# Two-token-tile hybrid decoder: attention, state-space branch, gated feed-forward, layer by layer

A Trainium2 kernel in raw Bass, and a series of changes to it. Each change is traced through the code, then its result is given.

The kernel runs `DEPTH` layers over 256 tokens, streaming the weight matrices, all but the dt columns of `w_in`, as pairs of 128-row tiles through a ring of `RING = 4` slots. The sync queue loads a pair into `raw`, ScalarE copies it to a float32r high part, VectorE subtracts to get the low part, and TensorE accumulates three products per tile into PSUM banks 0 to 3. Banks 4 to 7 serve the transposes, the state-space scan and the attention scores, interleaved with the weight pairs at fixed values of `p`. Ordering between engines is explicit: each stage raises a semaphore and its consumers wait for a count, with `lo_split` and `pair_used` running `RING` ahead of the pairs done. The residual stays in `xr` and is stored after the last layer.

## The inputs

The reference program's inputs, by name, type and shape:

~~~text
x: float32 [1, 256, 2048]
attn_norm_w: float32 [2, 2048]
w_in: float32 [2, 2048, 4624]
q_norm_w: float32 [2, 64]
k_norm_w: float32 [2, 64]
sinks: float32 [2, 16]
conv_w: float32 [2, 4, 2048]
conv_b: float32 [2, 2048]
dt_bias: float32 [2, 16]
a_log: float32 [2, 16]
d_skip: float32 [2, 16]
ssm_norm_w: float32 [2, 1024]
w_out: float32 [2, 2048, 2048]
ffn_norm_w: float32 [2, 2048]
w_gate: float32 [2, 2048, 5632]
w_up: float32 [2, 2048, 5632]
w_down: float32 [2, 5632, 2048]
~~~

## The kernel

This version passes the check below. Parts that the changes do not touch are left out, as marked.

~~~python
import math
from contextlib import ExitStack
import concourse.bass as bass
from concourse import mybir
ALU = mybir.AluOpType
ACT = mybir.ActivationFunctionType
F32 = mybir.dt.float32
F32R = mybir.dt.float32r
BF16 = mybir.dt.bfloat16
AX_X = mybir.AxisListType.X
P = 128
N = 512
HEAD = 64
Q_PER_KV = 4
CONV_W = 4
EPS = 1e-6
NEG = -1.0e30
RING = 4
WARM = 12
LEAD = 3
B_, C_ = 2, 3
def hybrid_decoder(nc, x, attn_norm_w, w_in, q_norm_w, k_norm_w, sinks, conv_w, conv_b, dt_bias, a_log,
                   d_skip, ssm_norm_w, w_out, ffn_norm_w, w_gate, w_up, w_down, out):
    DEPTH, D, _ = w_in.shape
    T = x.shape[1] // P
    TOK = T * P
    KT = D // P
    HQ = sinks.shape[1]
    HKV = HQ // Q_PER_KV
    HS = dt_bias.shape[1]
    GROUPS = 4
    HPG = HS // GROUPS
    GW = HPG * HEAD
    FF = w_gate.shape[2]
    FCH = FF // N
    DCH = D // N
    CT = N // P
    PPG = KT // 2
    assert T == 2 and KT == 16 and HQ == 16 and HS == 16 and FF == FCH * N and PPG % RING == 0
    KV_COL = HQ * HEAD
    Z_COL = KV_COL + 2 * HKV * HEAD
    XBC_COL = Z_COL + HS * HEAD
    DT_COL = XBC_COL + conv_b.shape[1]
    IN_COLS = [XBC_COL + N * j for j in range(4)] + [KV_COL, 0, N, Z_COL, Z_COL + N]
    G_IN = len(IN_COLS)
    OUT_ROWS = [0, 2, 4, 8, 10, 6, 12, 14]
    P_OUT = G_IN * PPG
    P_FF = P_OUT + DCH * PPG
    FT = FF // P
    PER_FF = 2 * PPG
    P_DOWN = P_FF + FCH * PER_FF
    DOWN = FT // 2
    PAIRS = P_DOWN + DCH * DOWN
    ALL = DEPTH * PAIRS
    GROUPS_ALL = G_IN + DCH + 2 * FCH + DCH
    def weights_stationary(p):
        return P_FF <= p < P_DOWN
    def bank_of(layer, idx):
        return 2 * ((layer * GROUPS_ALL + idx) % 2)
    def in_bank(layer, g):
        return bank_of(layer, g)
    def out_bank(layer, n):
        return bank_of(layer, G_IN + n)
    def gate_bank(layer, c):
        return bank_of(layer, G_IN + DCH + 2 * c)
    def up_bank(layer, c):
        return bank_of(layer, G_IN + DCH + 2 * c + 1)
    def down_bank(layer, n):
        return bank_of(layer, G_IN + DCH + 2 * FCH + n)
    V_ATTN, V_FFN, V_SSM, V_CB, V_CW = 0, KT, 2 * KT, 2 * KT + 8, 2 * KT + 8 + 16
    V_Q = V_CW + CONV_W * 16
    V_K = V_Q + 1
    VROWS = V_K + 1
    SLOPES = [float(2.0 ** (-8.0 * (h + 1) / HQ)) for h in range(HQ)]
    ctx = ExitStack()
    with ctx:
        def sb(name, shape, dt=F32, align=32):
            return ctx.enter_context(nc.sbuf_tensor(name, shape, dt, align_bytes=align))
        def sem(name):
            return ctx.enter_context(nc.semaphore(name))
        ps = ctx.enter_context(nc.psum_tensor("ps", [P, 8, N], F32))
        dta_ = nc.alloc_sbuf_tensor_at("dta", [P, T, HS], F32, offset=16512)
        dt = nc.alloc_sbuf_tensor_at("dt", [P, T, HS], F32, offset=16512 + 128)
        ncum = nc.alloc_sbuf_tensor_at("ncum", [P, T, HS], F32, offset=16512 + 256)
        raw = sb("raw", [P, RING, 2, N], F32, 512)
        w_hi = sb("w_hi", [P, RING, 2, N], F32R, 512)
        sb("w_hi_gap", [P, P])
        w_lo = sb("w_lo", [P, RING, 2, N], F32R, 512)
        sb("w_lo_gap", [P, P])
        at_w, w_size = 33280, RING * 2 * N * 4 + P * 4
        w_hi_s = nc.alloc_sbuf_tensor_at("w_hi_s", [P, RING, 2, N], F32R, offset=at_w + 64)
        w_lo_s = nc.alloc_sbuf_tensor_at("w_lo_s", [P, RING, 2, N], F32R, offset=at_w + w_size + 64)
        def split_buffers(p):
            return (w_hi_s, w_lo_s) if weights_stationary(p) else (w_hi, w_lo)
        xr = sb("xr", [P, T, D], F32, 128)
        h_hi = sb("h_hi", [P, KT, TOK], F32R, 128)
        h_lo = sb("h_lo", [P, KT, TOK], F32R, 128)
        stage = sb("stage", [P, 2, T, N])
        ident = sb("ident", [P, P])
        identb = sb("identb", [P, P], BF16)
        tri = sb("tri", [P, P])
        maskb = sb("maskb", [P, HPG, P], BF16)
        dist = sb("dist", [P, 3 * P])
        MEANS = [D, HEAD, GW]
# ... lines 105 to 129 left out
        PIECE = 32
# ... lines 131 to 140 left out
        TILE = TOK * 4
# ... lines 142 to 149 left out
        def under(name, shape):
            size = 4 * math.prod(shape[1:])
            for at, end in free.items():
                if at + size <= end:
                    placed[name] = at
                    del free[at]
                    free[at + size] = end
                    return nc.alloc_sbuf_tensor_at(name, shape, F32, offset=at)
            raise ValueError(name)
# ... lines 159 to 209 left out
            def __init__(self, eng, s):
                self.eng, self.s, self.n = eng, s, 0
            def done(self, ins):
                self.n += 1
                ins.then_inc(self.s, 1)
                self.eng.wait_ge(self.s, self.n)
        def load_x(eng, n):
            cols = slice(n * N, (n + 1) * N)
            eng.dma_start(xr[:, :, cols], x[0, :, cols].rearrange("(t p) d -> p t d", p=P)).then_inc(x_landed[n], 16)
        block = ctx.enter_context(nc.Block())
        @block.sync
        def _(sp):
            load_x(sp, 0)
            def load_pair(slot, pair, source):
                sp.wait_ge(lo_split, pair + 1)
                sp.dma_start(raw[:, slot, :, :], source.rearrange("o (k p) n -> p (o k) n", p=P)) \
                    .then_inc(raw_landed[slot], 16)
            def load_rows(layer):
# ... lines 228 to 235 left out
                for at, src in ((V_Q, q_norm_w), (V_K, k_norm_w)):
                    sp.dma_start(vrows[at:at + 1, :].rearrange("o (w d) -> o w d", w=2),
                                 src[one, :].unsqueeze(1).broadcast_to([1, 2, HEAD])).then_inc(rows_landed, 16)
            def store(n):
                sp.wait_ge(down_added, (DEPTH - 1) * DCH + n + 1)
                sp.dma_start(out[0, :, n * N:(n + 1) * N].rearrange("(t p) d -> p t d", p=P),
                             xr[:, :, n * N:(n + 1) * N]).then_inc(stored, 16)
# ... lines 243 to 267 left out
        def _(pool):
            own = Steps(pool, pool_step)
            def once(ins, n=[0]):
                n[0] += 1
                ins.then_inc(set_up, 1)
                pool.wait_ge(set_up, n[0])
# ... lines 274 to 307 left out
            for layer in range(DEPTH):
                one = slice(layer, layer + 1)
                for dst, src in ((dtb, dt_bias), (alog, a_log), (dskip, d_skip), (sink, sinks)):
                    pool.dma_start(dst[:, :], src[one, :].partition_broadcast(P)).then_inc(params_landed, 16)
                pool.dma_start(wdt[:, :, :], w_in[one, :, DT_COL:DT_COL + HS].rearrange("o (k p) n -> p (o k) n", p=P)) \
                    .then_inc(params_landed, 16)
                def power(out_, v, total, n, done):
                    def const(i):
                        c = numbers[:, i:i + 1]
                        return c.broadcast_to([P, v.shape[1]]) if len(v.shape) == 2 else \
                            c.unsqueeze(2).broadcast_to([P, v.shape[1], v.shape[2]])
                    own.done(pool.tensor_tensor(v, total, const(MEANS.index(n)), ALU.mult))
                    own.done(pool.tensor_tensor(v, v, const(3), ALU.add))
                    done(pool.tensor_tensor(out_, v, const(4), ALU.pow))
# ... lines 322 to 343 left out
                    def spread(v):
                        return v.unsqueeze(2).broadcast_to([P, HPG, HEAD])
                    def heads(v):
                        return v.rearrange("p (h d) -> p h d", d=HEAD)
# ... lines 348 to 385 left out
        def _(pe):
            def products(slot, pair, rows, bank, lhs_hi, lhs_lo, first, last):
                pe.wait_ge(lo_split, pair + (1 + RING))
                for k in range(2):
                    for lhs, w in ((lhs_hi, w_hi), (lhs_lo, w_hi), (lhs_hi, w_lo)):
                        for t in range(T):
                            done = nc.tensor.matmul(ps[:, bank + t, :], lhs[:, rows + k, t * P:(t + 1) * P],
                                                    w[:, slot, k, :],
                                                    start=(first and k == 0 and w is w_hi and lhs is lhs_hi),
                                                    stop=(last and k == 1 and w is w_lo))
                done.then_inc(pair_used, 1)
            def turned(bank, tiles, s, parts=1):
                for i, (at, src) in enumerate(tiles):
                    done = nc.tensor.transpose(ps[0:src.shape[1], bank + at // N, at % N:at % N + src.shape[0]],
                                               src, ident[0:src.shape[0], 0:src.shape[0]])
                    if (i + 1) % (len(tiles) // parts) == 0:
                        done.then_inc(s, 1)
            def chunk_tiles(v, n=CT):
                return [(m * TOK + t * P, v(t)[:, m * P:(m + 1) * P]) for m in range(n) for t in range(T)]
# ... lines 405 to 414 left out
            def conv_in(layer, j):
                pe.wait_ge(act_evac, layer * G_IN + (j + 1))
                if j:
                    pe.wait_ge(tok_ready, layer * 3 + j)
                else:
                    pe.wait_ge(h_lo_ready, layer * 16 + 8)
                turned(4, chunk_tiles(lambda t: stage[:, j % 2, t, :]), ch_psum)
            def conv_out(layer, j):
                pe.wait_ge(silu_ready, layer * 4 + (j + 1))
                if j == B_:
                    tiles = [(g * P, bt[:, g, 0:P]) for g in range(GROUPS)]
                else:
                    tiles = [(t * N + m * P, acc[:, m, t * P:(t + 1) * P]) for t in range(T) for m in range(CT)]
                turned(4, tiles, tok_psum)
            def dt_products(layer):
                pe.wait_ge(wdt_lo_ready, layer + 1)
                for k in range(KT):
                    for h in (h_hi, h_lo):
                        done = nc.tensor.matmul(ps[:, 6, 0:TOK], wdt_s[:, k * 2 * HS:k * 2 * HS + P], h[:, k, :],
                                                start=(k == 0 and h is h_hi), stop=(k == KT - 1 and h is h_lo))
                done.then_inc(dt_psum, 1)
            def turn_dt(layer):
                pe.wait_ge(dtT_ready, layer + 1)
                turned(7, [(t * P, dtT[:, t * P:(t + 1) * P]) for t in range(T)], dt_turned)
            def cumulate(layer):
                pe.wait_ge(const_ready, 1)
                pe.wait_ge(dta_ready, layer * 2 + 2)
                for t in range(T):
                    nc.tensor.matmul(ps[:, 6, t * HS:(t + 1) * HS], tri[:, :], dta_[:, t, :], start=True, stop=True)
                nc.tensor.matmul(ps[:, 6, 2 * HS:3 * HS], tri[:, P - 1:P].broadcast_to([P, P]), dta_[:, 0, :], start=True, stop=True) \
                    .then_inc(cum_psum, 1)
            def turn_cum(layer):
                pe.wait_ge(cpart_ready, layer + 1)
                for t in range(T):
                    last = nc.tensor.matmul(ps[:, 7, t * P:(t + 1) * P],
                                            cpart[:, t, :, :].rearrange("p a h -> p (a h)"), identb[:, :],
                                            start=True, stop=True)
                last.then_inc(cumT_psum, 1)
            def scan_a(layer, u):
# ... lines 454 to 463 left out
                for k in range(HPG):
                    h = g * HPG + k
                    nc.tensor.matmul(ps[:, 6, k * P:(k + 1) * P], pick[:, h:h + 1].broadcast_to([P, P]),
                                     cumT[:, c * P:(c + 1) * P], start=False, stop=(k == HPG - 1), skip_group_check=True)
                cols = slice(c * P, (c + 1) * P)
                nc.tensor.matmul(ps[:, 7, 0:P], bt[:, g, cols], ctm[:, g, cols], start=True, stop=True) \
                    .then_inc(seg_psum, 1)
            def scan_b(layer, u):
# ... lines 472 to 474 left out
                for k in range(HPG):
                    nc.tensor.matmul(ps[:, 7, 2 * P + k * HEAD:2 * P + (k + 1) * HEAD], decay[:, u % 2, k, :],
                                     xdt[:, u % 2, k * HEAD:(k + 1) * HEAD], start=True, stop=True)
                if c == 0:
                    if g == 0:
                        pe.wait_ge(tok_ready, layer * 3 + 3)
                    last = nc.tensor.matmul(ps[:, 6, 0:GW], btok[:, g, :], xde[:, :], start=True, stop=True)
                else:
                    pe.wait_ge(state_ready, layer * 4 + (g + 1))
                    last = nc.tensor.matmul(ps[:, 6, 0:GW], ctm[:, g, P:2 * P], state[:, :], start=True, stop=True)
                last.then_inc(y_psum, 1)
            def turn_qk(layer, k):
                pe.wait_ge(qk_scaled, layer * 3 + (k + 1))
                if k == 2:
                    pe.wait_ge(sc_ready, layer * 8 + 2)
                elif k == 1:
                    pe.wait_ge(qkT_ready, layer * 3 + 1)
                if k == 0:
                    tiles = chunk_tiles(lambda t: acc[:, 2 * t:2 * t + 2, :].rearrange("p a c -> p (a c)"))
                else:
                    tiles = chunk_tiles(lambda t: stage[:, k % 2, t, :])
                turned(6 if k == 2 else 4, tiles, qkT_psum)
            def scores(layer, a):
                pe.wait_ge(qkT_ready, layer * 3 + (2 if a < 2 else 3))
                if a == 0:
                    pe.wait_ge(y_ready, layer * 8 + 8)
                else:
                    pe.wait_ge(sc_ready, layer * 8 + a)
                for half in range(2):
                    rows, j = slice(half * HEAD, (half + 1) * HEAD), 2 * a // Q_PER_KV
                    nc.tensor.matmul(ps[:, 6 + half, 0:P], qT[rows, a, 0:P], kT[rows, j, 0:P], start=True, stop=True)
                    last = nc.tensor.matmul(ps[:, 6 + half, P:3 * P], qT[rows, a, P:2 * P], kT[rows, j, :],
                                            start=True, stop=True)
                last.then_inc(sc_psum, 1)
            def turn_p(layer, a):
                pe.wait_ge(p_scaled, layer * 8 + (a + 1))
                if a == 7:
                    pe.wait_ge(mg_lo, layer * 4 + 2)
                elif a:
                    pe.wait_ge(ma_lo, layer * 8 + a)
                turned(4, [(half * N + i * P, sc[:, a % 2, half, i * P:(i + 1) * P])
                           for half in range(2) for i in range(3)], pT_psum)
            def weigh_v(layer, a):
                pe.wait_ge(pT_act, layer * 8 + (a + 1))
                pe.wait_ge(pT_dve, layer * 8 + (a + 1))
                j = 2 * a // Q_PER_KV
                for keys in range(T):
                    for half in range(2):
                        last = nc.tensor.matmul(ps[half * HEAD:(half + 1) * HEAD, 4, keys * P:TOK], vtok[:, keys, j, :],
                                                pT[:, half, keys * TOK:TOK + keys * P], start=(keys == 0),
                                                stop=(keys == T - 1))
                last.then_inc(pv_psum, 1)
            def turn_g(layer, z):
                pe.wait_ge(g_normed, layer * 4 + 2 * (z + 1))
                if z == 0:
                    pe.wait_ge(ma_lo, layer * 8 + 7)
                else:
                    pe.wait_ge(ma_lo, layer * 8 + 8)
                turned(4, chunk_tiles(lambda t: ys[:, t, z * N:(z + 1) * N]), gT_psum, 2)
            def products_turned(slot, pair, rows, bank, first, last):
                pe.wait_ge(lo_split, pair + (1 + RING))
                for k in range(2):
                    for m in range(CT):
                        for h, w in ((h_hi, w_hi_s), (h_lo, w_hi_s), (h_hi, w_lo_s)):
                            done = nc.tensor.matmul(ps[:, bank + m // 2, m % 2 * TOK:(m % 2 + 1) * TOK],
                                                    w[:, slot, k, m * P:(m + 1) * P], h[:, rows + k, :],
                                                    start=(first and k == 0 and w is w_hi_s and h is h_hi and m % 2 == 0),
                                                    stop=(last and k == 1 and w is w_lo_s), skip_group_check=True)
                done.then_inc(pair_used, 1)
            def spread_rs(layer):
                pe.wait_ge(rs_ready, layer * 2 + 2)
                for t in range(T):
                    last = nc.tensor.transpose(ps[:, 6, t * P:(t + 1) * P], rs[:, t:t + 1].broadcast_to([P, P]),
                                               ident[:, :])
                last.then_inc(rsb_psum, 1)
            def turn_vecs(layer):
                pe.wait_ge(rows_landed, layer * 112 + 112)
                turned(6, [(0, vrows[:, :])], vec_psum)
            pe.wait_ge(ident_ready, 1)
            for _ in range(WARM):
                nc.tensor.matmul(ps[:, 5, 0:P], ident[:, :], ident[:, :], start=True, stop=True)
            for layer in range(DEPTH):
# ... lines 557 to 562 left out
                for g in range(G_IN):
# ... lines 564 to 569 left out
                    for q in range(PPG):
# ... lines 571 to 588 left out
                        if 14 <= p < 38 and p % 8 == 6:
                            conv_out(layer, p // 8 - 1)
                        if p in (43, 51):
                            turn_qk(layer, (p - 43) // 8)
                        if 40 <= p < 56:
                            (scan_a, scan_b)[p % 2](layer, (p - 40) // 2)
                        if 56 <= p and p % 2 == 0:
                            scores(layer, (p - 56) // 2)
                        if 59 <= p and p % 2:
                            turn_p(layer, (p - 59) // 2)
                        if 60 <= p and p % 2 == 0:
                            weigh_v(layer, (p - 60) // 2)
                        if p == 59:
                            turn_qk(layer, 2)
                for n in range(DCH):
                    if n < 2:
                        pe.wait_ge(act_evac, layer * G_IN + (G_IN - 1 + n))
                    else:
                        pe.wait_ge(mixed_added, layer * DCH + (n - 1))
                    for q, r in enumerate(OUT_ROWS):
                        p = P_OUT + n * PPG + q
                        if n == 0 and r < 8:
                            pe.wait_ge(ma_lo, layer * 8 + (r + 2))
                        if n == 0 and r >= 8:
                            pe.wait_ge(mg_lo, layer * 4 + (r // 2 - 3))
                        products(q % RING, base + p, r, out_bank(layer, n), m_hi, m_lo, q == 0, q == PPG - 1)
                        if p == 72:
                            weigh_v(layer, 6)
# ... lines 617 to 623 left out
                        if n and q == 1:
                            if n == 1:
                                pe.wait_ge(mg_lo, layer * 4 + 4)
                                pe.wait_ge(ma_lo, layer * 8 + 8)
                            turn_x(layer, 1, n - 1)
                for c in range(FCH):
# ... lines 630 to 649 left out
                for n in range(DCH):
                    if n == 0:
                        pe.wait_ge(gate_scaled, layer * FCH + FCH)
                    elif n == 1:
                        pe.wait_ge(ff_ready, layer * FCH + FCH)
                    else:
                        pe.wait_ge(down_added, layer * DCH + (n - 1))
                    for q in range(DOWN):
                        if n == 0 and q % 2 == 0:
                            pe.wait_ge(ff_lo, layer * FCH + (q // 2 + 1))
                        products(q % RING if n % 2 == 0 else (q + 2) % RING, base + (P_DOWN + n * DOWN + q), 2 * q,
                                 down_bank(layer, n), f_hi, f_lo, q == 0, q == DOWN - 1)
                        if layer + 1 < DEPTH and n == 0 and q == 0:
                            turn_vecs(layer + 1)
                        if layer + 1 < DEPTH and n and q == 1:
                            if n == 2:
                                pe.wait_ge(vec_ready, layer + 2)
                            turn_x(layer + 1, 0, n - 1)
        @block.scalar
        def _(act):
            own = Steps(act, act_step)
            def split(pair):
                slot = pair % RING
                act.wait_ge(raw_landed[slot], 16 * (pair // RING + 1))
                reaches_next = P_FF <= pair % PAIRS < P_FF + RING - 1
                act.wait_ge(pair_used, pair + (2 if reaches_next else 1))
                nc.scalar.copy(split_buffers(pair % PAIRS)[0][:, slot, :, :], raw[:, slot, :, :]).then_inc(hi_split, 1)
            def turned_hi(dst, row, bank, vec, turned_, first, s):
                for b in range(2):
                    act.wait_ge(turned_, first + b)
                    for k in range(2):
                        m = 2 * b + k
                        last = nc.scalar.activation(dst[:, row + m, :], ps[:, bank + b, k * TOK:(k + 1) * TOK],
                                                    ACT.Copy, scale=vecs[:, vec + m:vec + m + 1])
                    last.then_inc(s, 1)
            def x_hi(layer, norm, n):
                turned_hi(h_hi, CT * n, 4 + 2 * (n % 2), (V_ATTN, V_FFN)[norm] + CT * n, xT_psum,
                          layer * 16 + (norm * 8 + 2 * n + 1), h_hi_ready)
            def squares(layer, out_, src, total, last=False):
                ins = nc.scalar.activation(out_, src, ACT.Square, accum_out=total)
                if last:
                    ins.then_inc(x_squares, 1)
                else:
                    own.done(ins)
            def x_square(layer, i):
                t, half = i // 2, i % 2
                for n in (2 * half, 2 * half + 1):
                    act.wait_ge(x_landed[n], 16)
                squares(layer, stage[:, 0].rearrange("p t n -> p (t n)"), xr[:, t, half * 2 * N:(half + 1) * 2 * N],
                        ssx[:, t, half:half + 1], i == 3)
            def x_chunk_squares(layer, norm, n):
                if norm:
                    act.wait_ge(mixed_added, layer * DCH + (n + 1))
                else:
                    act.wait_ge(down_added, (layer - 1) * DCH + (n + 1))
                for t in range(T):
                    squares(layer, stage[:, 0, t, :], xr[:, t, n * N:(n + 1) * N], ssx[:, t, n:n + 1],
                            n == DCH - 1 and t == T - 1)
            def evacuate(layer, g):
                act.wait_ge(pair_used, layer * PAIRS + ((g + 1) * PPG + RING))
                if g == 0:
                    act.wait_ge(rs_ready, layer * 2 + 1)
                if 2 <= g < 6:
                    act.wait_ge(ch_psum, layer * 4 + (g - 1))
                if g == 6:
                    act.wait_ge(qk_scaled, layer * 3 + 1)
                if g in (7, 8):
                    act.wait_ge(qkT_psum, layer * 3 + (g - 5))
                width = HKV * HEAD if g == 4 else N
                for t in range(T):
                    last = nc.scalar.activation(stage[:, g % 2, t, 0:width], ps[:, in_bank(layer, g) + t, 0:width],
                                                ACT.Silu if g >= 7 else ACT.Copy, scale=rs[:, t:t + 1])
                    if g == 4:
                        last = nc.scalar.activation(vtok[:, t, :, :], ps[:, in_bank(layer, g) + t, width:N]
                                                    .rearrange("p (h d) -> p h d", d=HEAD), ACT.Copy, scale=rs[:, t:t + 1])
                last.then_inc(act_evac, 1)
                if 4 <= g < 7:
                    for t in range(T):
                        v = ps[:, in_bank(layer, g) + t, 0:width]
                        last = nc.scalar.activation(v, v, ACT.Square, scale=rs[:, t:t + 1])
                    last.then_inc(qk_squares, 1)
            def silu(layer, j):
                act.wait_ge(conv_ready, layer * 4 + (j + 1))
                dst = bt if j == B_ else ctm if j == C_ else acc
                nc.scalar.activation(dst[:, :, :], acc[:, :, :], ACT.Silu).then_inc(silu_ready, 1)
            def to_tokens(layer, j):
                act.wait_ge(tok_psum, layer * 3 + (j + 1))
                if j == B_:
                    last = nc.scalar.copy(btok[:, :, :], ps[:, 4, :].rearrange("p (g s) -> p g s", g=GROUPS))
                else:
                    for t in range(T):
                        last = nc.scalar.copy(ys[:, t, j * N:(j + 1) * N], ps[:, 4 + t, :])
                last.then_inc(tok_ready, 1)
            def scale_qk(layer, k):
                act.wait_ge(qkT_psum, layer * 3 + (k + 1))
                for b in range(2):
                    dst = kT[:, 2 * b:2 * b + 2, :] if k == 0 else qT[:, 4 * (k - 1) + 2 * b:4 * (k - 1) + 2 * b + 2, :]
                    last = nc.scalar.activation(dst, ps[:, (6 if k == 2 else 4) + b, :].rearrange("p (a c) -> p a c", a=2), ACT.Copy,
                                                scale=vecs[:, V_K:V_K + 1] if k == 0 else qw[:, :])
                last.then_inc(qkT_ready, 1)
            def decays(layer, u):
                g, c = u // 2, u % 2
                act.wait_ge(seg_psum, layer * 8 + (u + 1))
                for k in range(HPG):
                    h = g * HPG + k
                    last = nc.scalar.activation(decay[:, u % 2, k, :], ps[:, 6, k * P:(k + 1) * P], ACT.Exp,
                                                bias=ncum[:, c, h:h + 1])
                last.then_inc(decay_ready, 1)
            def exps(layer, a):
                act.wait_ge(sc_ready, layer * 8 + (a + 1))
                for half in range(2):
                    for t in range(T):
                        v = sc[:, a % 2, half, t * P:(2 * t + 1) * P]
                        nc.scalar.activation(v, v, ACT.Exp, bias=mx[:, 2, half, t:t + 1],
                                             accum_out=p_total[:, a % 2, half, t:t + 1])
                nc.scalar.activation(es[:, a % 2, :, :], mx[:, 3, :, :], ACT.Exp).then_inc(p_ready, 1)
            def p_out(layer, a):
                act.wait_ge(pT_psum, layer * 8 + (a + 1))
                nc.scalar.copy(pT[:, 0, :], ps[:, 4, 0:3 * P]).then_inc(pT_act, 1)
            def ao_hi(layer, a):
                act.wait_ge(pv_psum, layer * 8 + (a + 1))
                nc.scalar.copy(m_hi[:, a, :], ps[:, 4, 0:TOK]).then_inc(ma_hi, 1)
            def gate_squares(layer, z):
                act.wait_ge(gated, layer * 2 + (z + 1))
                for t in range(T):
                    for g in range(2):
                        ins = nc.scalar.activation(stage[:, 1 - z, t, g * GW:(g + 1) * GW],
                                                   ys[:, t, z * N + g * GW:z * N + (g + 1) * GW], ACT.Square,
                                                   accum_out=ssg[:, z, t, g:g + 1])
                ins.then_inc(g_squares, 1)
            def g_hi(layer, z):
                turned_hi(m_hi, 8 + CT * z, 4, V_SSM + CT * z, gT_psum, layer * 4 + (2 * z + 1), mg_hi)
            def rsb_out(layer):
                act.wait_ge(rsb_psum, layer + 1)
                nc.scalar.copy(rsb[:, :], ps[:, 6, 0:TOK]).then_inc(rsb_ready, 1)
            def silu_gate(layer, c):
                act.wait_ge(gate_scaled, layer * FCH + c + 1)
                v = stage[:, 0].rearrange("p t n -> p (t n)")
                nc.scalar.activation(v, v, ACT.Silu).then_inc(gate_silu, 1)
            def ff_high(layer, c):
                act.wait_ge(ff_ready, layer * FCH + c + 1)
                nc.scalar.copy(f_hi[:, CT * c:CT * (c + 1), :],
                               stage[:, 1].rearrange("p t (a c) -> p (t a) c", a=2)).then_inc(ff_hi, 1)
            act.wait_ge(ident_ready, 1)
# ... lines 794 to 796 left out
            own.done(nc.scalar.copy(vecs[:, :], ps[:, 6, 0:VROWS]))
            nc.scalar.mul(qw[:, :], vecs[:, V_Q:V_Q + 1], HEAD ** -0.5).then_inc(vec_ready, 1)
            x_hi(0, 0, 0)
            split(1)
            x_hi(0, 0, 1)
            split(2)
            for layer in range(DEPTH):
                base = layer * PAIRS
                for p in range(PAIRS):
# ... lines 806 to 814 left out
                    if p == 6:
                        act.wait_ge(params_landed, layer * 80 + 80)
                        nc.scalar.copy(wdt_parts[:, :, 0, :], wdt[:, :, :]).then_inc(wdt_hi_ready, 1)
                    if p % 8 == 7 and p < 63:
                        evacuate(layer, p // 8)
# ... lines 820 to 823 left out
                    if p == 20:
                        act.wait_ge(cumT_psum, layer + 1)
                        nc.scalar.copy(cumT[:, :], ps[:, 7, 0:TOK]).then_inc(cumT_ready, 1)
                    if p == 19:
                        act.wait_ge(cum_ready, layer + 1)
# ... lines 829 to 834 left out
                    if p in (43, 51):
                        scale_qk(layer, (p - 43) // 8)
                    if 40 <= p < 56:
                        u = (p - 40) // 2
                        if p % 2 == 0:
                            decays(layer, u)
                        elif u % 2 == 0:
                            act.wait_ge(y_psum, layer * 8 + (u + 1))
                            nc.scalar.copy(state[:, :], ps[:, 6, 0:GW]).then_inc(state_ready, 1)
                    if 57 <= p < 73 and p % 2:
                        exps(layer, (p - 57) // 2)
                    if 59 <= p < 75 and p % 2:
                        p_out(layer, (p - 59) // 2)
                    if p == 59:
                        scale_qk(layer, 2)
                    if 60 <= p < 76 and p % 2 == 0:
                        ao_hi(layer, (p - 60) // 2)
                    if p in (63, 71):
                        evacuate(layer, p // 8)
                    if p in (72, 76):
                        g_hi(layer, (p - 72) // 4)
                    if p in (64, 72):
                        gate_squares(layer, (p - 64) // 8)
                    if p in (81, 89, 97, 105):
                        x_hi(layer, 1, (p - 81) // 8)
                    if p in (82, 90, 98, 106):
                        x_chunk_squares(layer, 1, (p - 82) // 8)
                    if P_FF <= p < P_DOWN:
                        c, q = (p - P_FF) // PER_FF, (p - P_FF) % PER_FF
                        if c == 0 and q == PPG:
                            rsb_out(layer)
# ... lines 866 to 871 left out
                    if layer + 1 < DEPTH and p == P_DOWN + 1:
                        act.wait_ge(vec_psum, layer + 2)
                        own.done(nc.scalar.copy(vecs[:, :], ps[:, 6, 0:VROWS]))
                        nc.scalar.mul(qw[:, :], vecs[:, V_Q:V_Q + 1], HEAD ** -0.5).then_inc(vec_ready, 1)
                    if layer + 1 < DEPTH and p > P_DOWN + DOWN:
                        n, q = (p - P_DOWN) // DOWN - 1, (p - P_DOWN) % DOWN
# ... lines 878 to 882 left out
        def _(dve):
            own = Steps(dve, dve_step)
            v_ = nc.vector
            def split_lo(pair):
                slot = pair % RING
                dve.wait_ge(hi_split, pair + 1)
                hi, lo = split_buffers(pair % PAIRS)
                v_.tensor_tensor(lo[:, slot, :, :], raw[:, slot, :, :], hi[:, slot, :, :].bitcast(F32),
                                 ALU.subtract).then_inc(lo_split, 1)
            def turned_lo(dst, hi, row, bank, vec, hi_ready, first, s):
                for b in range(2):
                    dve.wait_ge(hi_ready, first + b)
                    for k in range(2):
                        m = 2 * b + k
                        last = v_.scalar_tensor_tensor(dst[:, row + m, :], ps[:, bank + b, k * TOK:(k + 1) * TOK],
                                                       vecs[:, vec + m:vec + m + 1], hi[:, row + m, :].bitcast(F32),
                                                       ALU.mult, ALU.subtract)
                    last.then_inc(s, 1)
            def x_lo(layer, norm, n):
                turned_lo(h_lo, h_hi, CT * n, 4 + 2 * (n % 2), (V_ATTN, V_FFN)[norm] + CT * n, h_hi_ready,
                          layer * 16 + (norm * 8 + 2 * n + 1), h_lo_ready)
            def x_sum(layer, norm, n):
                dve.wait_ge(x_squares, layer * 2 + (norm + 1))
                v_.tensor_reduce(xsum[:, :], ssx[:, :, 0:n], AX_X, ALU.add).then_inc(x_sums, 1)
            def wdt_low(layer):
                dve.wait_ge(wdt_hi_ready, layer + 1)
                v_.tensor_tensor(wdt_parts[:, :, 1, :], wdt[:, :, :], wdt_parts[:, :, 0, :].bitcast(F32), ALU.subtract) \
                    .then_inc(wdt_lo_ready, 1)
            def dt_out(layer):
                dve.wait_ge(const_ready, 1)
                dve.wait_ge(dt_psum, layer + 1)
                v_.tensor_copy(dtT[:, :], ps[:, 6, 0:TOK]).then_inc(dtT_ready, 1)
            def dt_in(layer):
                dve.wait_ge(dt_turned, layer + 1)
# ... lines 917 to 944 left out
            def cum_out(layer):
                dve.wait_ge(cum_psum, layer + 1)
                own.done(v_.tensor_copy(cums[:, :, :], ps[:, 6, 0:3 * HS].rearrange("p (a h) -> p a h", a=3)))
                v_.tensor_scalar(ncum[:, :, :], cums[:, 0:2, :], -1.0, None, ALU.mult)
                v_.tensor_tensor(togo[:, :], cums[:, 2, :], cums[:, 0, :], ALU.subtract).then_inc(cum_ready, 1)
                own.done(v_.tensor_copy(cpart[:, :, 0, 0:HS], cums[:, 0:2, :]))
                own.done(v_.tensor_tensor(crest[:, :, :], cums[:, 0:2, :], cpart[:, :, 0, 0:HS], ALU.subtract))
# ... lines 952 to 958 left out
                def tap(w):
                    at = V_CW + w * 16 + tile_
                    return vecs[:, at:at + 1]
# ... lines 962 to 979 left out
            def mask_cb(layer, u):
                dve.wait_ge(decay_ready, layer * 8 + (u + 1))
                d = decay[:, u % 2, :, :]
                v_.tensor_tensor(d, d, ps[:, 7, 0:P].unsqueeze(1).broadcast_to([P, HPG, P]), ALU.mult) \
                    .then_inc(mt_ready, 1)
# ... lines 985 to 997 left out
            def score(layer, a):
# ... lines 999 to 1001 left out
                for half in range(2):
                    last = v_.scalar_tensor_tensor(sc[:, a % 2, half, :], dist[:, :], SLOPES[2 * a + half],
                                                   ps[:, 6 + half, 0:3 * P], ALU.mult, ALU.add)
                own.done(last)
                for t in range(T):
# ... lines 1007 to 1010 left out
                v_.tensor_scalar(mx[:, 2, :, :], mx[:, 1, :, :], -1.0, None, ALU.mult)
                v_.tensor_tensor(mx[:, 3, :, :], snk, mx[:, 1, :, :], ALU.subtract).then_inc(sc_ready, 1)
            def p_out(layer, a):
                dve.wait_ge(pT_psum, layer * 8 + (a + 1))
                v_.tensor_copy(pT[:, 1, :], ps[:, 5, 0:3 * P]).then_inc(pT_dve, 1)
            def normalise(layer, a):
                dve.wait_ge(p_ready, layer * 8 + (a + 1))
                own.done(v_.tensor_tensor(den[:, 0, :, :], p_total[:, a % 2, :, :], es[:, a % 2, :, :], ALU.add))
                own.done(v_.reciprocal(den[:, 1, :, :], den[:, 0, :, :]))
                for t in range(T):
                    v = sc[:, a % 2, :, t * P:(2 * t + 1) * P]
                    last = v_.tensor_tensor(v, v, den[:, 1, :, t:t + 1].broadcast_to([P, 2, (t + 1) * P]), ALU.mult)
                last.then_inc(p_scaled, 1)
            def ao_lo(layer, a):
                dve.wait_ge(ma_hi, layer * 8 + (a + 1))
                v_.tensor_tensor(m_lo[:, a, :], ps[:, 4, 0:TOK], m_hi[:, a, :].bitcast(F32), ALU.subtract) \
                    .then_inc(ma_lo, 1)
            def g_lo(layer, z):
                turned_lo(m_lo, m_hi, 8 + CT * z, 4, V_SSM + CT * z, mg_hi, layer * 4 + (2 * z + 1), mg_lo)
            def add_mixed(layer, n):
                dve.wait_ge(pair_used, layer * PAIRS + (P_OUT + (n + 1) * PPG + RING))
                for t in range(T):
                    v = xr[:, t, n * N:(n + 1) * N]
                    last = v_.tensor_tensor(v, v, ps[:, out_bank(layer, n) + t, :], ALU.add)
                last.then_inc(mixed_added, 1)
            def add_down(layer, n):
                dve.wait_ge(pair_used, layer * PAIRS + (P_DOWN + (n + 1) * DOWN + RING))
                for t in range(T):
                    v = xr[:, t, n * N:(n + 1) * N]
                    last = v_.scalar_tensor_tensor(v, ps[:, down_bank(layer, n) + t, :], rs[:, t:t + 1], v,
                                                   ALU.mult, ALU.add)
                last.then_inc(down_added, 1)
            def by_tile(v):
                return v.rearrange("p b (a c) -> p (b a) c", a=2)
            def scale_gate(layer, c):
                if c == 0:
                    dve.wait_ge(rsb_ready, layer + 1)
                dve.wait_ge(pair_used, layer * PAIRS + (P_FF + c * PER_FF + PPG + RING))
                at = gate_bank(layer, c)
                v_.tensor_tensor(by_tile(stage[:, 0]), by_tile(ps[:, at:at + 2, :]),
                                 rsb[:, :].unsqueeze(1).broadcast_to([P, CT, TOK]), ALU.mult).then_inc(gate_scaled, 1)
            def form_ff(layer, c):
                dve.wait_ge(pair_used, layer * PAIRS + (P_FF + (c + 1) * PER_FF + RING))
                dve.wait_ge(gate_silu, layer * FCH + c + 1)
                at = up_bank(layer, c)
                v_.tensor_tensor(stage[:, 1], ps[:, at:at + 2, :], stage[:, 0], ALU.mult).then_inc(ff_ready, 1)
            def ff_low(layer, c):
                dve.wait_ge(ff_hi, layer * FCH + c + 1)
                tiles = slice(CT * c, CT * (c + 1))
                v_.tensor_tensor(f_lo[:, tiles, :], by_tile(stage[:, 1]), f_hi[:, tiles, :].bitcast(F32),
                                 ALU.subtract).then_inc(ff_lo, 1)
            split_lo(0)
            x_lo(0, 0, 0)
# ... lines 1064 to 1126 left out
_INS = ['x', 'attn_norm_w', 'w_in', 'q_norm_w', 'k_norm_w', 'sinks', 'conv_w', 'conv_b', 'dt_bias', 'a_log',
        'd_skip', 'ssm_norm_w', 'w_out', 'ffn_norm_w', 'w_gate', 'w_up', 'w_down']
def kernel(**inputs):
# ... lines 1130 to 1135 left out
    for name in _INS:
        a = _np.ascontiguousarray(inputs[name])
        arrays[f"in_{name}_dram"] = a
        args.append(nc.dram_tensor(f"in_{name}_dram", a.shape, _mybir.dt.from_np(a.dtype), kind="ExternalInput").ap())
    shape = inputs['x'].shape
    args.append(nc.dram_tensor("out_0_dram", shape, _mybir.dt.float32, kind="ExternalOutput").ap())
# ... lines 1142 to 1145 left out
~~~

## The check

Each version is built for the chip and then run in the instruction-level simulator with its race detector on. The run must end, and the outputs must be finite and agree with the reference within bounds. A version can fail by a data race (a PSUM bank conflict among them), a semaphore race, a deadlock, NaN or inf, wrong values, a read of memory that it has not written, or a refusal by the build. The simulator fills memory that was never written with NaN and refuses most reads of bytes that still belong to an earlier tile.

## Change 1, to the kernel above

~~~diff
--- before.py
+++ after.py
@@ -83,13 +83,12 @@
         dt = nc.alloc_sbuf_tensor_at("dt", [P, T, HS], F32, offset=16512 + 128)
         ncum = nc.alloc_sbuf_tensor_at("ncum", [P, T, HS], F32, offset=16512 + 256)
         raw = sb("raw", [P, RING, 2, N], F32, 512)
-        w_hi = sb("w_hi", [P, RING, 2, N], F32R, 512)
-        sb("w_hi_gap", [P, P])
-        w_lo = sb("w_lo", [P, RING, 2, N], F32R, 512)
-        sb("w_lo_gap", [P, P])
-        at_w, w_size = 33280, RING * 2 * N * 4 + P * 4
-        w_hi_s = nc.alloc_sbuf_tensor_at("w_hi_s", [P, RING, 2, N], F32R, offset=at_w + 64)
-        w_lo_s = nc.alloc_sbuf_tensor_at("w_lo_s", [P, RING, 2, N], F32R, offset=at_w + w_size + 64)
+        w_hi_all = sb("w_hi", [P, RING, 2 * N + 32], F32R, 128)
+        w_lo_all = sb("w_lo", [P, RING, 2 * N + 32], F32R, 128)
+        def shifted(buffer, by):
+            return buffer[:, :, by:by + 2 * N].rearrange("p s (k n) -> p s k n", k=2)
+        w_hi, w_lo = shifted(w_hi_all, 0), shifted(w_lo_all, 0)
+        w_hi_s, w_lo_s = shifted(w_hi_all, 16), shifted(w_lo_all, 16)
         def split_buffers(p):
             return (w_hi_s, w_lo_s) if weights_stationary(p) else (w_hi, w_lo)
         xr = sb("xr", [P, T, D], F32, 128)
@@ -671,8 +670,7 @@
             def split(pair):
                 slot = pair % RING
                 act.wait_ge(raw_landed[slot], 16 * (pair // RING + 1))
-                reaches_next = P_FF <= pair % PAIRS < P_FF + RING - 1
-                act.wait_ge(pair_used, pair + (2 if reaches_next else 1))
+                act.wait_ge(pair_used, pair + 1)
                 nc.scalar.copy(split_buffers(pair % PAIRS)[0][:, slot, :, :], raw[:, slot, :, :]).then_inc(hi_split, 1)
             def turned_hi(dst, row, bank, vec, turned_, first, s):
                 for b in range(2):
~~~

The change makes the plain and stationary weight buffers two views, 16 elements apart, of padded slots, and `split` always waits for `pair_used` at `pair + 1`. Two things are to be checked: whether every slot of `w_hi_s` and `w_lo_s` stays inside its own padded row, and whether the new allocations leave every buffer placed after them at an address that overlaps nothing live.

Each padded row holds `2 * N + 32` = 1056 elements. The plain view takes elements 0 to 1023 and the stationary view 16 to 1039, so slot `s` of either ends before the next row at `1056 * (s + 1)`. The previous occupant of a row is pair `pair - 4`. `pair_used` runs `RING` ahead, as `evacuate` shows with `(g + 1) * PPG + RING`, so a count of `pair + 1` means that pair `pair - 4` has been multiplied. Its products had waited for `lo_split`, so `split_lo` had read the row too. The new `split_lo` waits for `hi_split` at `pair + 1`, raised by the guarded copy, so the `w_lo` row is equally free.

The old buffer took 4 * 1024 * 4 = 16384 bytes and its gap 512, which is 16896. The new one takes 4 * 1056 * 4 = 16896. From 33280, the second buffer starts at 50176 and ends at 67072 in both layouts. All three are multiples of 128, so `xr` and everything behind it keep their addresses.

Verdict: it passes the check.

Result: the version passed the check.

## Change 2, to the kernel above

~~~diff
--- before.py
+++ after.py
@@ -493,9 +493,9 @@
                     tiles = chunk_tiles(lambda t: acc[:, 2 * t:2 * t + 2, :].rearrange("p a c -> p (a c)"))
                 else:
                     tiles = chunk_tiles(lambda t: stage[:, k % 2, t, :])
-                turned(6 if k == 2 else 4, tiles, qkT_psum)
+                turned(4, tiles, qkT_psum)
             def scores(layer, a):
-                pe.wait_ge(qkT_ready, layer * 3 + (2 if a < 2 else 3))
+                pe.wait_ge(qkT_ready, layer * 3 + (2 if a < 4 else 3))
                 if a == 0:
                     pe.wait_ge(y_ready, layer * 8 + 8)
                 else:
@@ -508,10 +508,13 @@
                 last.then_inc(sc_psum, 1)
             def turn_p(layer, a):
                 pe.wait_ge(p_scaled, layer * 8 + (a + 1))
+                if a == 1:
+                    pe.wait_ge(qkT_ready, layer * 3 + 3)
                 if a == 7:
                     pe.wait_ge(mg_lo, layer * 4 + 2)
-                elif a:
-                    pe.wait_ge(ma_lo, layer * 8 + a)
+                if a:
+                    pe.wait_ge(pT_act, layer * 8 + a)
+                    pe.wait_ge(pT_dve, layer * 8 + a)
                 turned(4, [(half * N + i * P, sc[:, a % 2, half, i * P:(i + 1) * P])
                            for half in range(2) for i in range(3)], pT_psum)
             def weigh_v(layer, a):
~~~

The change sends the third `turn_qk` to banks 4 and 5, lets `scores` 2 and 3 start earlier, and makes `turn_p` wait on `pT_act` and `pT_dve` instead of `ma_lo`. Two things are to be checked: whether `scale_qk` at `k == 2` reads the banks now written, and whether results of `turn_p` and `weigh_v` in those banks are read before being overwritten.

`scale_qk` still reads `ps[:, (6 if k == 2 else 4) + b, :]`, so for `k == 2` it takes banks 6 and 7, while the transposes now land in banks 4 and 5. The queries for heads 8 to 15 would be wrong.

The write itself collides earlier. In the body of `p == 59` the tensor queue issues `turn_p(layer, 0)` into banks 4 and 5, then `turn_qk(layer, 2)`, whose first tile lands at column 0 of bank 4. ScalarE's `p_out(layer, 0)` reads `ps[:, 4, 0:3 * P]`. `turn_qk` waits for `qk_scaled` and for `sc_ready` at `layer * 8 + 2`. ScalarE itself waits for that same `sc_ready` count in `exps(layer, 1)`, which it runs before `p_out`, so the count says nothing about `p_out`. `pT_act` at `layer * 8 + 1` is waited for in `weigh_v` at `p == 60`, behind this write.

The write and the read of bank 4 are unordered, on the same bytes. `scale_qk` needs `qkT_psum`, raised after the write. The lost `ma_lo` wait also exposes the `weigh_v` product to `turn_p(layer, 1)`, but only at `p == 61`.

Verdict: it fails with a data race.

Result: the version failed with a data race.

~~~text
PsumBankConflict: PSUM bank conflict (core 0): PE WRITE(ps) and the earlier Activation READ(ps) both use PSUM bank 4, partitions 0-31, and nothing orders them: the earlier instruction is Activation instruction #174 and engine PE is only synchronized with Activation instructions through #166. Two engines may not access one 2048-byte PSUM bank within the same 32-partition quadrant at the same time, reads included and whether or not their bytes overlap (here partitions 0-127 on Activation and 0-127 on PE): the bank is one single-ported RAM per partition and the hardware does not arbitrate. On trn2 the NEFF runs to completion and NRT reports TRAINIUM_NC_ERROR_TYPE_PSUM_COLLISION (NRT_EXEC_COMPLETED_WITH_ERR, code 1004), a colliding read can return corrupted data and a colliding Activation or DVE write is mostly dropped; measured for every pairing of a PE write, an Activation read or write and a DVE read or write in one block, clean across quadrants and across banks. Order the two with a semaphore wait, or put them on different banks. (neuron-cc's scheduler fences such pairs, in a pass concourse does not run; Tile serializes the accesses to each PSUM bank.)
[cut]
~~~

## Change 3, to the kernel above

~~~diff
--- before.py
+++ after.py
@@ -671,8 +671,7 @@
             def split(pair):
                 slot = pair % RING
                 act.wait_ge(raw_landed[slot], 16 * (pair // RING + 1))
-                reaches_next = P_FF <= pair % PAIRS < P_FF + RING - 1
-                act.wait_ge(pair_used, pair + (2 if reaches_next else 1))
+                act.wait_ge(pair_used, pair + 1)
                 nc.scalar.copy(split_buffers(pair % PAIRS)[0][:, slot, :, :], raw[:, slot, :, :]).then_inc(hi_split, 1)
             def turned_hi(dst, row, bank, vec, turned_, first, s):
                 for b in range(2):
~~~

The change drops the `reaches_next` case from `split`, so every pair waits for `pair_used` at `pair + 1`. Two things are to be checked: whether at the start of `P_FF` a slot write to `w_hi_s` touches no bytes of `w_hi` that `products` has yet to read, and whether the matching `split_lo` write to `w_lo_s` is equally clear of unread bytes of `w_lo`.

`P_OUT` is 9 * 8 = 72 and `P_FF` is 72 + 4 * 8 = 104, so pair 104 is the first stationary one, in slot 0. `w_hi_s` starts 64 bytes past `at_w`, so its slot 0 covers bytes 33344 to 37440. Slot 1 of `w_hi` starts at 33280 + 4096 = 37376. The copy overwrites the first 64 bytes of slot 1, which holds pair 101.

`split(104)` waits for `pair_used` at 105, and that count runs 4 ahead, so pairs through 100 are multiplied. `raw_landed[0]` follows a load that waited for `lo_split` at 105, again pair 100. Neither says that `split_lo(101)` has read `hi[:, slot, :, :]` in slot 1, nor that `products` has. ScalarE's write and VectorE's read of those 64 bytes are unordered.

`w_lo_s` slot 0 likewise reaches 64 bytes into `w_lo` slot 1, which `products` for pair 101 reads, and `split_lo(104)` waits only for `hi_split` at 105. The faulty ScalarE copy raises that count, so the `w_hi` race comes first.

Verdict: it fails with a data race.

Result: the version failed with a data race.

~~~text
RaceCondition: Single-core race (core 0)
WRITE(w_hi_s_52) without proper synchronization with prior op READ(w_hi) which is DVE instruction #374, but this WRITE is only synchronized with DVE instructions through #369.
Prior Instruction I-20497 : DVE TensorTensor wait:S[hi_split]>=102 out=[dt.float32r@w_lo_set+1024:[[4096, 128], [1, 1024]]] in=[dt.float32@raw_set+1024:[[4096, 128], [1, 1024]], dt.float32@w_hi_set+1024:[[4096, 128], [1, 1024]]] op=AluOpType.subtract  update:S[lo_split]++1
Current Instruction I-17471 : ACT TensorCopy wait:S[pair_used]>=105 out=[dt.float32r@w_hi_s_52_set:[[4096, 128], [1, 1024]]] in=[dt.float32@raw_set:[[4096, 128], [1, 1024]]]  update:S[hi_split]++1
~~~
